# A change to a kernel

A Trainium2 kernel in Tile. Each change is traced through the code before it is run; then its result is given, and at the end why.

## The inputs

From the reference program:

~~~python
D_MODEL = 1024
BATCH = 1
SEQ = 512
DEPTH = 1
CTX_LEN = 256
GRID_W = 64
HEAD_DIM = 128
N_Q_HEADS = D_MODEL // HEAD_DIM
N_KV_HEADS = N_Q_HEADS // 4
GQA_GROUP = N_Q_HEADS // N_KV_HEADS
ROPE_AXIS_DIM = HEAD_DIM // 2
ROPE_THETA = 10000.0
Q_BLOCK = 128
CONV_DIM = D_MODEL
CONV_WIDTH = 31
PEER_HEADS = 8
PEER_N_KEYS = 128
PEER_EXPERTS = PEER_N_KEYS * PEER_N_KEYS
PEER_TOPK = 16
PEER_KEY_DIM = 256
PEER_HALF = PEER_KEY_DIM // 2
PEER_CHUNK = 128
N_MOD = 6
EPS = 1e-6
Q_W = N_Q_HEADS * HEAD_DIM
KV_W = N_KV_HEADS * HEAD_DIM
IN_SPLITS = (Q_W, Q_W + KV_W, Q_W + 2 * KV_W, Q_W + 2 * KV_W + 2 * CONV_DIM, Q_W + 2 * KV_W + 2 * CONV_DIM + D_MODEL)
IN_W = IN_SPLITS[-1] + D_MODEL
HEAD_DIM_2 = 64
MOBA_HEADS = D_MODEL // 128
MOBA_WIDTH = MOBA_HEADS * HEAD_DIM_2
DIFF_HEADS = D_MODEL // 256
DIFF_QK_WIDTH = DIFF_HEADS * 2 * HEAD_DIM_2
DIFF_VDIM = 2 * HEAD_DIM_2
DIFF_WIDTH = DIFF_HEADS * DIFF_VDIM
MIX_WIDTH = MOBA_WIDTH + DIFF_WIDTH
MOBA_BLOCK = 256
def setup_inputs(seed=0):
    out = dict(first_inputs(seed))
    for name, value in second_inputs(seed + 1).items():
        if name != "x":
            out[name + "_2"] = value
    return out
def setup_inputs(seed=0):
    import zlib
    import numpy as np
    out = dict(_drawn_inputs(seed))
    spreads = {}
    factors = {'ctx': 4.842,
     'b_mod': 3.986,
     'norm1_g': 3.053,
     'q_norm_g': 8.0,
     'k_norm_g': 8.0,
     'conv_b': 8.0,
     'conv_ln_g': 2.921,
     'conv_ln_b': 8.0,
     'norm_g_2': 4.241,
     'moba_q_norm_2': 8.0,
     'moba_k_norm_2': 8.0,
     'diff_q_norm_2': 7.897,
     'diff_k_norm_2': 8.0,
     'lambda_q1_2': 4.359,
     'lambda_k1_2': 3.419,
     'lambda_q2_2': 3.068,
     'lambda_k2_2': 8.0,
     'diff_subln_2': 24.776}
    for name, (base, spread) in spreads.items():
        noise = np.random.default_rng([zlib.crc32(name.encode()), seed]).standard_normal(out[name].shape)
        drawn = base * np.exp(spread * noise) if base else spread * noise
        out[name] = __import__('jax').numpy.asarray(drawn.astype(out[name].dtype))
    for name, factor in factors.items():
        out[name] = (out[name] * factor).astype(out[name].dtype)
    return out
~~~

## The kernel

This version passes the check below. Parts that the changes do not touch are left out, as marked.

~~~python
import itertools
import math
from contextlib import ExitStack, contextmanager
import numpy as np
import concourse.bass as bass
import concourse.tile as tile
from concourse import mybir
from concourse._compat import with_exitstack
F32 = mybir.dt.float32
F32R = mybir.dt.float32r
BF16 = mybir.dt.bfloat16
U32 = mybir.dt.uint32
I32 = mybir.dt.int32
AF = mybir.ActivationFunctionType
OP = mybir.AluOpType
AX = mybir.AxisListType
D, T, TC = 1024, 512, 256
KD, NT = 8, 4
EPS = 1e-6
BIG = 3.0e38
ND = 384
NCAND = 80
CST_PAD = 104
@with_exitstack
def block_mixer_kernel(ctx: ExitStack, tc: tile.TileContext, a, out, dbg=None, stop=None):
    nc = tc.nc
    V, S, P, G, SY = nc.vector, nc.scalar, nc.tensor, nc.gpsimd, nc.sync
    cst = ctx.enter_context(tc.tile_pool(name="cst", bufs=1))
    sm = ctx.enter_context(tc.tile_pool(name="sm", bufs=1))
    sb = ctx.enter_context(tc.tile_pool(name="sb", bufs=1))
    ps = [tc.alloc_tile_pool(name="ps", bufs=1, space=bass.MemoryType.PSUM), 2]
    dr = ctx.enter_context(tc.tile_pool(name="dr", bufs=1, space=bass.MemoryType.DRAM))
    def pm(tag="pm"):
        return ps[0].tile([128, 512], F32, name=tag, tag=tag, bufs=ps[1][tag] if isinstance(ps[1], dict) else ps[1])
    turn = itertools.cycle("aab")
    def pd(tag=None):
        tag = tag or next(turn)
        return ps[0].tile([128, 1024], F32, name="pd" + tag, tag="pd" + tag, bufs=2 if tag == "a" else 1)
    @contextmanager
    def behind(n):
        p0 = tc.cur_priority
        tc.cur_priority = p0 + n
        yield
        tc.cur_priority = p0
    def dump(name, ap):
        if dbg is not None and name in dbg:
            SY.dma_start(dbg[name], ap)
    ident = cst.tile([128, 128], F32, name="ident")
    SY.dma_start(ident, a["ident"])
    ones = cst.tile([128, 128], F32, name="ones")
    V.memset(ones, 1.0)
    cols = cst.tile([128, 8, 40], F32, name="cols")
    SY.dma_start(cols, a["cols"])
    bmod = cst.tile([128, 48], F32, name="bmod")
    SY.dma_start(bmod, a["b_mod"])
    cst.tile([128, CST_PAD], F32, name="cst_pad")
    N1G, N2G, CB, LG, LB, FNG, NG2 = (cols[:, :, i] for i in range(7))
    DW = cols[:, :, 7:38]
    def split(hi, lo, src):
        S.activation(hi, src, AF.Copy)
        V.tensor_tensor(lo, src, hi.bitcast(F32), op=OP.subtract)
    def wsplit(src, k, n, raw=None):
        if raw is None:
            raw = sb.tile([128, k, n], F32, name="wraw", tag="wraw", bufs=3)
        SY.dma_start(raw, src)
        hi = sb.tile([128, k, n], F32R, name="whi", tag="whi", bufs=4)
        lo = sb.tile([128, k, n], F32R, name="wlo", tag="wlo", bufs=4)
        split(hi, lo, raw)
        return hi, lo
    def nat(src, jobs):
        for i in range(2):
            hi, lo = wsplit(src[:, 4 * i:4 * i + 4, :], 4, 256)
            for n, (o, x) in enumerate(jobs):
                for k in range(4):
                    (xh, xl), f, l = x(4 * i + k), i + k + n % 2 == 0, 4 * i + k == KD - 1
                    P.matmul(o, xh, hi[:, k, :], start=f, stop=False, skip_group_check=True)
                    P.matmul(o, xh, lo[:, k, :], start=False, stop=False, skip_group_check=True)
                    P.matmul(o, xl, hi[:, k, :], start=False, stop=l, skip_group_check=True)
                if n % 2:
                    yield
    def run(gen):
        for _ in gen:
            pass
    def wfeat(src):
        hi, lo = wsplit(src, KD, 128)
        return lambda k: (hi[:, k, :], lo[:, k, :])
    def mm3(o, lhs, rhs, first=True, last=True):
        (lh, ll), (rh, rl) = lhs, rhs
        P.matmul(o, lh, rh, start=first, stop=False)
        P.matmul(o, lh, rl, start=False, stop=False)
        P.matmul(o, ll, rh, start=False, stop=last)
    def gemm(o, lf, rf, n=KD):
        for k in range(n):
            mm3(o, lf(k), rf(k), k == 0, k == n - 1)
    def rsq(v, n, name):
        r = sm.tile([128, n], F32, name=name + "r", tag="rsq_r", bufs=4)
        t = sm.tile([128, n], F32, name=name + "t", tag="rsq_t", bufs=4)
        S.activation(t, v, AF.Sqrt)
        V.reciprocal(r, t)
        V.tensor_tensor(t, r, r, op=OP.mult)
        V.scalar_tensor_tensor(t, t, -0.5, v, op0=OP.mult, op1=OP.mult)
        V.scalar_tensor_tensor(r, t, 1.5, r, op0=OP.add, op1=OP.mult)
        return r
    def bcast_rows(r, n, p=None):
        if p is None:
            p = pm()
        for t in range(n):
            P.transpose(p[:, t * 128:(t + 1) * 128], r[:, t:t + 1].to_broadcast([128, 128]), ident)
        return p
    def ones_sum(chunks, n, width):
        p = pm()
        for k in range(n):
            P.matmul(p[:, :width], ones, chunks(k), start=k == 0, stop=k == n - 1)
        return p
    def diag(p, n, c, name):
        v = sm.tile([128, n], F32, name=name + "v", tag="diag_v", bufs=4)
        j = sb.tile([128, 128], F32, name=name + "j", tag="diag_j", bufs=2)
        for t in range(n):
            V.tensor_tensor_reduce(out=j, in0=p[:, t * 128:(t + 1) * 128], in1=ident, scale=1.0, scalar=0.0,
                                   op0=OP.mult, op1=OP.add, accum_out=v[:, t:t + 1])
        return v
    def summed(chunks):
        c = [chunks(k) for k in range(2)]
        t = sb.tile([128, 512], F32, name="sum", tag="tmp", bufs=4)[:, :c[0].free_size()]
        V.tensor_tensor(t, c[0], c[1], op=OP.add)
        for k in range(2, KD):
            V.tensor_tensor(t, t, chunks(k), op=OP.add)
        return ones_sum(lambda k: t, 1, c[0].free_size())
    def rstd_rows(xf, width, denom, name, out=None):
        def chunk(k):
            q = sb.tile([128, 512], F32, name="sq", tag="tmp", bufs=4)
            S.activation(q[:, :width], xf(k), AF.Square)
            return q[:, :width]
        p = summed(chunk)
        n = width // 128
        v = diag(p, n, 1.0, name)
        V.tensor_scalar(v, v, 1.0 / denom, EPS, op0=OP.mult, op1=OP.add)
        return bcast_rows(rsq(v, n, name), n, out)
    def normed(xf, width, A, B, hi, lo, rb, keep=None, ks=range(KD)):
        for k in ks:
            t = sb.tile([128, 512], F32, name="nt", tag="tmp", bufs=4)[:, :width]
            V.scalar_tensor_tensor(t, xf(k), A[:, k:k + 1], rb[:, :width], op0=OP.mult, op1=OP.mult)
            h, l = (z[k // 4][:, k % 4, :width] if isinstance(z, list) else z[:, k, :width] for z in (hi, lo))
            if B is None:
                S.activation(h, t, AF.Copy)
                V.tensor_tensor(l, t, h.bitcast(F32), op=OP.subtract)
            else:
# ... lines 148 to 151 left out
    ct = cst.tile([128, KD, 2], F32, name="ct")
    SY.dma_start(ct, a["cT"])
    sc = cst.tile([128, KD, 2], F32, name="silc")
    S.activation(sc, ct, AF.Silu)
    mod = cst.tile([128, 48, 2], F32, name="mod")
    xs = sb.tile([128, KD, T], F32, name="xs", tag="xs")
    pa = tc.alloc_tile_pool(name="pa", bufs=1)
    cx = pa.tile([128, KD, TC], F32, name="cx", tag="acc_b")
    hxh = sb.tile([128, KD, T], F32R, name="hxh", tag="hxh")
    hxl = sb.tile([128, KD, T], F32R, name="hxl", tag="hxl")
    mrow = {}
    fw = {}
    def mod_load(q):
        for i in range(2):
            for s in range(2):
                if q == 2 and s == 0:
                    if i == 0:
                        two = pa.tile([128, 2, 4, 256], F32, name="fw", tag="acc_a")
                    fw[q, s, i] = two[:, i]
                else:
                    tag = ("kth", "ktl")[i] if q == 2 else "qo%d" % (4 * (q == 1) + 2 * s + i)
                    fw[q, s, i] = pa.tile([128, 4, 256], F32, name="fw", tag=tag)
                SY.dma_start(fw[q, s, i], a["w_mod"][4 * s + q][:, 4 * i:4 * i + 4, :])
    def mod_rows(q, bank):
# ... lines 176 to 180 left out
        mrow[q] = pa.tile([2, 512], F32, name="mrow", tag="mrow", bufs=2)
        for z in range(4):
# ... lines 183 to 185 left out
            else:
                S.activation(o, i, AF.Copy)
    def mod_cols(q):
        r = mrow.pop(q)
        p = pm()
        for z in range(4):
            P.matmul(p[:, 2 * z:2 * z + 2], r[:, z * 128:(z + 1) * 128], ident[:2, :2], start=True, stop=True)
        V.tensor_tensor(mod[:, :16].rearrange("p (s c) t -> p s c t", s=2)[:, :, 2 * q:2 * q + 2, :],
                        p[:, :8].rearrange("p (s c t) -> p s c t", s=2, t=2),
                        bmod[:, :16].rearrange("p (s c) -> p s c", s=2)[:, :, 2 * q:2 * q + 2, None].to_broadcast([128, 2, 2, 2]),
                        op=OP.add)
    def mod_col(b, bank):
        r = mrow.pop(b)
        q = bank()
        for c in range(2):
            P.matmul(q[:, 2 * c:2 * c + 2], r[:, c * 128:(c + 1) * 128], ident[:2, :2], start=True, stop=True)
        V.tensor_tensor(mod[:, 2 * b:2 * b + 2, :], q[:, :4].rearrange("p (c t) -> p c t", t=2),
                        bmod[:, 2 * b:2 * b + 2, None].to_broadcast([128, 2, 2]), op=OP.add)
    c_d = dr.tile([128, D], F32, name="c_d")
    crow = []
    def mod_sum(c):
        raw = sb.tile([128, D], F32, name="mraw", tag="wraw", bufs=3)
        SY.dma_start(raw, a["w_modT"][c - 16])
        V.scalar_tensor_tensor(raw, raw, 1.0, crow[0], op0=OP.mult, op1=OP.mult, accum_out=mod[:, c, 0:1])
        if c % 8 == 7:
            V.tensor_tensor(mod[:, c - 7:c + 1, 0], mod[:, c - 7:c + 1, 0], bmod[:, c - 7:c + 1], op=OP.add)
    A1 = cst.tile([128, 2, KD], F32, name="A1")
    rbs = pa.tile([128, T], F32, name="rbs", tag="vf")
    def hx(k, s=slice(0, T)):
        return hxh[:, k, s], hxl[:, k, s]
    rows = pd("b")
    heads0 = [pd("a"), pd("a")]
    FIRST = 0, 8, 1, 9
    raws, wfirst = [], []
    ready = [0] * 4
    def first_load():
        raws.append(sb.tile([128, KD, 128], F32, name="wraw", tag="wraw", bufs=3))
        SY.dma_start(raws[-1], a["w_in_f"][FIRST[len(raws) - 1]])
    def first_split():
        hi = sb.tile([128, KD, 128], F32R, name="whi", tag="whi", bufs=4)
        lo = sb.tile([128, KD, 128], F32R, name="wlo", tag="wlo", bufs=4)
        split(hi, lo, raws[len(wfirst)])
        wfirst.append((hi, lo))
    def first_block(n, upto):
        o = heads0[n // 2][:, n % 2 * 512:n % 2 * 512 + 512]
        for k in range(ready[n], upto):
            mm3(o, [z[:, k, :] for z in wfirst[n]], hx(k), k == 0, k == KD - 1)
        ready[n] = upto
    def mod_scale(q):
        mod_cols(q)
        ks = slice(2 * q, 2 * q + 2)
        for j in range(2):
            V.scalar_tensor_tensor(A1[:, j, ks], mod[:, 8 + 2 * q:10 + 2 * q, j], 1.0, N1G[:, ks], op0=OP.add, op1=OP.mult)
        nt = {}
        for k in range(2 * q, 2 * q + 2):
            nt[k] = sb.tile([128, 512], F32, name="nt", tag="tmp", bufs=4)
            V.scalar_tensor_tensor(nt[k], xs[:, k, :], A1[:, 0, k:k + 1], rbs, op0=OP.mult, op1=OP.mult)
        for k in nt:
            S.activation(hxh[:, k, :], nt[k], AF.Identity, bias=mod[:, k:k + 1, 0])
        for k in nt:
            V.scalar_tensor_tensor(hxl[:, k, :], nt[k], mod[:, k:k + 1, 0], hxh[:, k, :].bitcast(F32), op0=OP.add, op1=OP.subtract)
    man = tc.manual_schedule()
    man.__enter__()
    for k in range(0, KD, 2):
        SY.dma_start(xs[:, k:k + 2, :], a["xT"][:, k:k + 2, :])
    mod_load(0)
    mod_load(1)
    first_load()
    first_load()
    mod_load(2)
    def square(k):
        z = sb.tile([128, 512], F32, name="sq", tag="tmp", bufs=4)
        S.activation(z, xs[:, k, :], AF.Square)
        return z
    v = diag(summed(square), NT, 1.0, "n1")
    V.tensor_scalar(v, v, 1.0 / D, EPS, op0=OP.mult, op1=OP.add)
    r = rsq(v, NT, "n1")
    mod_rows(0, rows[:, :512])
    first_load()
    mod_load(3)
    S.activation(rbs, bcast_rows(r, NT), AF.Copy)
    mod_scale(0)
    mod_rows(1, rows[:, 512:])
    mod_scale(1)
    first_split()
    first_split()
    for n in range(2):
        first_block(n, 4)
    first_load()
    mod_rows(2, rows[:, :512])
    mod_scale(2)
    first_split()
    first_block(2, 4)
    for n in range(3):
        first_block(n, 6)
    first_split()
    mod_rows(3, rows[:, 512:])
    mod_scale(3)
    first_block(3, 6)
    for n in range(4):
        first_block(n, 8)
    man.__exit__(None, None, None)
    kth = pa.tile([128, 2, 768], F32R, name="kth")
    ktl = pa.tile([128, 2, 768], F32R, name="ktl")
    vf = pa.tile([128, 6, 256], F32, name="vf")
    rope = pa.tile([128, 2, NT, 128], F32, name="rope", tag="qn", bufs=2)
    SY.dma_start(rope, a["rope"])
    xa = sb.tile([128, 8, 512], F32, name="xa", tag="xs")
    gq = xa[:, 7, :].rearrange("p (a b) -> p a b", a=4)
    SY.dma_start(gq, a["qk_g"])
    tabs = []
    for i in range(2):
        if i == 0:
            tb = pa.tile([128, 2, NT, 128], F32, name="tabq", tag="cb")
        else:
            tb = xa[:, 2:4, :].rearrange("p j (t d) -> p j t d", t=NT)
        for j in range(2):
            V.scalar_tensor_tensor(tb[:, j], rope[:, j], 128.0 ** -0.5 if i == 0 else 1.0,
                                   gq[:, None, 2 * i + j, :].to_broadcast([128, NT, 128]), op0=OP.mult, op1=OP.mult)
        tabs.append(tb)
    def tok(src, t):
        return lambda k: src(k, slice(t * 128, t * 128 + 128))
    def head_block(pp, ntile, tab, dst, gain=None):
        sq = sb.tile([128, 128], F32, name="hsq", tag="diag_j", bufs=2)
        ss = sm.tile([128, ntile * 2], F32, name="hss", tag="hss", bufs=2)
        qn = pa.tile([128, ntile, 2, 128], F32, name="qn", tag="qn", bufs=2)
        for t in range(ntile):
            for h in range(2):
                S.activation(sq, pp[:, t, h * 128:h * 128 + 128], AF.Square, accum_out=ss[:, t * 2 + h:t * 2 + h + 1])
        V.tensor_scalar(ss, ss, 1.0 / 128, EPS, op0=OP.mult, op1=OP.add)
        r = rsq(ss, ntile * 2, "hr")
        for t in range(ntile):
            for h in range(2):
                S.activation(qn[:, t, h, :], pp[:, t, h * 128:h * 128 + 128],
                             AF.Copy, scale=r[:, t * 2 + h:t * 2 + h + 1])
        if gain is None:
            m = xa[:, 4:6, :].rearrange("p a (b h d) -> p (a b) h d", h=2, d=128)
            s4, d4 = (z.rearrange("p t h (x y i) -> p t h x y i", x=2, y=2) for z in (qn, m))
            t4 = tab[:, 1].rearrange("p t (x y i) -> p t x y i", x=2, y=2)
            for h in range(2):
                for x in range(2):
                    V.tensor_tensor(d4[:, :, h, x], s4[:, :, h, x, ::-1, :], t4[:, :, x], op=OP.mult)
            V.tensor_tensor(qn, qn, tab[:, 0, :, None, :].to_broadcast([128, NT, 2, 128]), op=OP.mult)
            V.tensor_tensor(qn, qn, m, op=OP.add)
        else:
            V.tensor_tensor(qn, qn, gain, op=OP.mult)
        yield
        for h in range(2):
            p = pm()
            for t in range(ntile):
                P.transpose(p[:, t * 128:(t + 1) * 128], qn[:, t, h, :], ident)
            hi, lo = dst(h)
            split(hi, lo, p[:, :ntile * 128])
    def hc(k, s):
        return hch[k // 4][:, k % 4, s], hcl[k // 4][:, k % 4, s]
    def p4():
        return pd().rearrange("p (t n) -> p t n", n=256)
    qo = [None] * 8
    def qtile(h):
        if qo[h] is None:
            qo[h] = pa.tile([128, 2, T], F32R, name="qo%d" % h, tag="qo%d" % h)
        return qo[h][:, 0, :], qo[h][:, 1, :]
    PAD = 15
    ac = []
    acc = [None] * KD
    sig_d = dr.tile([128, 16, T], F32, name="sig_d")
    g = pa.tile([128, KD, T + 2 * PAD + 2], F32, name="g", tag="g")
    V.memset(g[:, :, :PAD], 0.0)
    V.memset(g[:, :, T + PAD:], 0.0)
    def feat(src, rhs, p=None):
        if p is None:
            p = pm()
        gemm(p, wfeat(src), rhs)
        return p
    CONV_FIRST = 2
    def conv_pair(b):
        for c in range(2):
            j = 2 * b + c
            if b == 0:
                p_a, p = heads0[c][:, :512], heads0[c][:, 512:]
            else:
                pp = pd("b") if j == 2 else pd()
                p_a = feat(a["w_in_f"][j], hx, pp[:, :512])
                p = feat(a["w_in_f"][8 + j], hx, pp[:, 512:])
            t = sb.tile([128, 512], F32, name="sgb", tag="tmp", bufs=4)
            S.activation(t, p, AF.Sigmoid)
            V.tensor_tensor(g[:, j, PAD:PAD + T], p_a, t, op=OP.mult)
            if j % 4 == 0:
                ac.append(pa.tile([128, 4, T], F32, name="acc", tag="acc_" + "ab"[j // 4]))
            acc[j] = ac[j // 4][:, j % 4, :]
            with behind(2500):
                V.tensor_scalar(acc[j], g[:, j, 0:T], DW[:, j, 0:1], CB[:, j:j + 1], op0=OP.mult, op1=OP.add)
                for i in range(1, 31):
                    V.scalar_tensor_tensor(acc[j], g[:, j, i:i + T], DW[:, j, i:i + 1], acc[j], op0=OP.mult, op1=OP.add)
    for b in range(CONV_FIRST):
        conv_pair(b)
    SY.dma_start(cx, a["ctxT"])
    rbc = rstd_rows(lambda k: cx[:, k, :], TC, D, "nc")
    hch, hcl = ([pa.tile([128, 4, TC], F32R, name="hc" + z, tag="qo%d" % (n + i)) for i in range(2)] for z, n in (("h", 4), ("l", 6)))
    normed(lambda k: cx[:, k, :], TC, A1[:, 1], mod[:, 0:8, 1], hch, hcl, rbc)
    cb = sb.tile([128, D], F32, name="cb", tag="wraw", bufs=3)
    SY.dma_start(cb, a["c_row"])
    S.activation(cb, cb, AF.Silu)
    SY.dma_start(c_d, cb)
    px, pk = p4(), p4()
    run(nat(a["w_in_n"][4], [(px[:, t, :], tok(hx, t)) for t in range(NT)] + [(pk[:, t, :], tok(hc, t)) for t in range(2)]))
    turns = [head_block(px, NT, tabs[1], lambda h: (kth[:, h, :T], ktl[:, h, :T])),
             head_block(pk, 2, None, lambda h: (kth[:, h, T:], ktl[:, h, T:]),
                        gain=gq[:, None, None, 2, :].to_broadcast([128, 2, 2, 128]))]
    for z in turns:
        next(z)
    px, pk = p4(), p4()
    run(nat(a["w_in_n"][5], [(px[:, t, :], tok(hx, t)) for t in range(NT)] + [(pk[:, t, :], tok(hc, t)) for t in range(2)]))
    S.activation(vf[:, :NT, :], px, AF.Copy)
    S.activation(vf[:, NT:, :], pk[:, :2, :], AF.Copy)
    for z in turns:
        run(z)
    def gate(j):
        pp = pd()[:, :512]
        p = feat(a["w_in_f"][16 + j], hx, pp)
        t = sb.tile([128, 512], F32, name="sgg", tag="tmp", bufs=4)
        S.activation(t, p, AF.Sigmoid)
        SY.dma_start(sig_d[:, j, :], t)
    for b in range(4):
        px = p4()
        run(nat(a["w_in_n"][b], [(px[:, t, :], tok(hx, t)) for t in range(NT)]))
        z = head_block(px, NT, tabs[0], lambda h: qtile(2 * b + h))
        next(z)
        if CONV_FIRST + b < 4:
            conv_pair(CONV_FIRST + b)
        else:
            n = 16 // CONV_FIRST
            j0 = (b + CONV_FIRST - 4) * n
            for j in range(j0, j0 + n - 2 * (b == 3)):
                gate(j)
        run(z)
    pT = sb.tile([128, 2, 6, 256], F32, name="pT", tag="hxh")
    oT = [None] * 8
    po = [None] * 8
    ln = {}
    def att_scores(i):
        h, qt = divmod(i, NT)
        q, kv = qo[h], h // 4
        s = pd("a")
        for n0, n1 in ((0, 512), (512, 768)):
            mm3(s[:, n0:n1], (q[:, 0, qt * 128:qt * 128 + 128], q[:, 1, qt * 128:qt * 128 + 128]),
                (kth[:, kv, n0:n1], ktl[:, kv, n0:n1]))
        st = sm.tile([128, 4], F32, name="ast", tag="ast", bufs=8)
        V.tensor_reduce(st[:, 0:1], s[:, :768], axis=AX.X, op=OP.max, negate=True)
        e = xa[:, 2 * (i % 3):2 * (i % 3) + 2, :].rearrange("p a b -> p (a b)")[:, :768]
        S.activation(e, s[:, :768], AF.Exp, bias=st[:, 0:1], accum_out=st[:, 1:2])
        V.reciprocal(st[:, 2:3], st[:, 1:2])
        if i % 2:
            S.activation(e, e, AF.Copy, scale=st[:, 2:3])
        else:
            V.tensor_scalar(e, e, st[:, 2:3], None, op0=OP.mult)
        return e
    def att_turn(i, e):
        qh, q2 = divmod(i % NT, 2)
        p = pd("b")[:, :768]
        for c in range(6):
            P.transpose(p[:, c * 128:c * 128 + 128], e[:, c * 128:c * 128 + 128], ident)
        S.activation(pT[:, qh, :, q2 * 128:q2 * 128 + 128], p.rearrange("p (c q) -> p c q", c=6), AF.Copy)
    def att_out(i, c0):
        h, qh = i // NT, i % NT // 2
        kv = h // 4
        if qh == 0 and c0 == 0:
            po[h] = pm()
        for c in range(c0, c0 + 3):
            P.matmul(po[h][:, qh * 256:qh * 256 + 256], vf[:, c, kv * 128:kv * 128 + 128], pT[:, qh, c, :],
                     start=c == 0, stop=c == 5)
        if qh == 1 and c0 == 3:
            o = pa.tile([128, 2, T], F32R, name="ot%d" % h, tag="qo%d" % h)
            split(o[:, 0, :], o[:, 1, :], po[h])
            oT[h] = o
    def conv_norm(stage):
        if stage == 0:
            ln["mu"] = xa[:, 6, :]
            S.activation(ln["mu"], summed(lambda k: acc[k]), AF.Copy, scale=1.0 / D)
        if stage == 1:
            for k in range(KD):
                V.tensor_tensor(acc[k], acc[k], ln["mu"], op=OP.subtract)
            ln["r"] = rstd_rows(lambda k: acc[k], T, D, "ln")
        if stage == 2:
            for k in range(KD):
                V.tensor_tensor(acc[k], acc[k], ln["r"], op=OP.mult)
    crow.append(pa.tile([128, D], F32, name="crow", tag="cb"))
    SY.dma_start(crow[0], c_d)
    NI = 8 * NT
    LN_AT = 31, 33, 34
    SILU_AT = 3
    e = {i: att_scores(i) for i in range(2)}
    for j in range(14, 16):
        gate(j)
    for i in range(NI):
        if i + 2 < NI:
            e[i + 2] = att_scores(i + 2)
        if i >= 3:
            att_out(*((i - 2, 0) if i % 2 else (i - 3, 3)))
        att_turn(i, e.pop(i))
        if i in LN_AT:
            conv_norm(LN_AT.index(i))
    att_out(NI - 3, 3)
    for c in (0, 3):
        att_out(NI - 1, c)
    cah = pa.tile([128, KD, T], F32R, name="cah", tag="g")
    cal = sb.tile([128, KD, T], F32R, name="cal", tag="xs")
    def gate_in(n):
        sg = pa.tile([128, T], F32, name="sg", tag="qn", bufs=2)
        SY.dma_start(sg, sig_d[:, n, :])
        return sg
    mg = [pa.tile([128, 3, T], F32, name="mg" + z, tag=z) for z in ("kth", "ktl", "vf")]
    for j in range(KD):
        sg = gate_in(j)
        if j % 2 == 0:
            pp = pd()
        p = feat(a["w_attn_o"][j], lambda k: (oT[k][:, 0, :], oT[k][:, 1, :]), pp[:, j % 2 * 512:j % 2 * 512 + 512])
        V.tensor_tensor(mg[j // 3][:, j % 3, :], p, sg, op=OP.mult)
        if NI + j in LN_AT:
            conv_norm(LN_AT.index(NI + j))
        if j >= SILU_AT:
            for k in range((j - SILU_AT) * KD // (KD - SILU_AT), (j + 1 - SILU_AT) * KD // (KD - SILU_AT)):
                S.activation(acc[k], acc[k], AF.Silu, scale=LG[:, k:k + 1], bias=LB[:, k:k + 1])
                split(cah[:, k, :], cal[:, k, :], acc[k])
        mod_sum(16 + j)
    mgh = sb.tile([128, KD, T], F32R, name="mgh", tag="hxh")
    mgl = sb.tile([128, KD, T], F32R, name="mgl", tag="hxl")
    for j in range(KD):
        sg = gate_in(8 + j)
        if j % 2 == 0:
            pp = pd()
        p = feat(a["w_conv_o"][j], lambda k: (cah[:, k, :], cal[:, k, :]), pp[:, j % 2 * 512:j % 2 * 512 + 512])
        t = sb.tile([128, 512], F32, name="m1", tag="tmp", bufs=4)
        V.tensor_tensor(t, p, sg, op=OP.mult)
        V.tensor_tensor(t, t, mg[j // 3][:, j % 3, :], op=OP.add)
        split(mgh[:, j, :], mgl[:, j, :], t)
        mod_sum(24 + j)
    xs = sb.tile([128, KD, T], F32, name="xs", tag="xs")
    SY.dma_start(xs, a["xT"])
    for j in range(KD):
        if j % 2 == 0:
            pp = pd()
        p = feat(a["w_out"][j], lambda k: (mgh[:, k, :], mgl[:, k, :]), pp[:, j % 2 * 512:j % 2 * 512 + 512])
        V.scalar_tensor_tensor(xs[:, j, :], p, mod[:, 16 + j, 0:1], xs[:, j, :], op0=OP.mult, op1=OP.add)
        mod_sum(32 + j)
    pa.release()
    dump("xs1", xs)
    if stop == "A":
        return
    A2 = cst.tile([128, KD], F32, name="A2")
    V.tensor_scalar(A2, mod[:, 32:40, 0], 1.0, None, op0=OP.add)
    V.tensor_tensor(A2, A2, N2G, op=OP.mult)
    hxh = sb.tile([128, KD, T], F32R, name="h2h", tag="hxh")
    hxl = sb.tile([128, KD, T], F32R, name="h2l", tag="hxl")
    pb = tc.alloc_tile_pool(name="pb", bufs=1)
    xn = pb.tile([128, D], F32, name="xn", tag="xn")
    xs_d = dr.tile([128, KD, T], F32, name="xs_d")
    def keep0(k, t):
        f = sb.tile([128, 512], F32, name="h2f", tag="tmp", bufs=4)
        V.tensor_scalar(f[:, :128], t[:, :128], mod[:, 24 + k:25 + k, 0], None, op0=OP.add)
        p = pm()
        P.transpose(p[:, :128], f[:, :128], ident)
        S.activation(xn[:, k * 128:k * 128 + 128], p[:, :128], AF.Copy)
    with behind(300):
        for b in range(20, 24):
            if b % 2 == 0:
                raw = pb.tile([128, 2, KD, 256], F32, name="mraw", tag="ring", bufs=2)
                SY.dma_start(raw, a["w_mod"][b:b + 2].rearrange("b p k n -> p b k n"))
            p = pd()
            for k in range(KD):
                P.matmul(p[:2, :256], sc[:, k, :], raw[:, b % 2, k, :], start=k == 0, stop=k == KD - 1)
            mrow[b] = pb.tile([2, 256], F32, name="mrow", tag="gn", bufs=5)
            S.activation(mrow[b], p[:2, :256], AF.Copy)
            if b > 20:
                mod_col(b - 1, pd)
        mod_col(23, pd)
    rb = rstd_rows(lambda k: xs[:, k, :], T, D, "n2")
    dump("mod", mod)
    normed(lambda k: xs[:, k, :], T, A2, mod[:, 24:32, 0], hxh, hxl, rb, keep=keep0)
    SY.dma_start(xs_d, xs)
    dump("hx2", xn)
    s16 = pb.tile([128, 8, 2, NT, 16], F32, name="s16", tag="oh_a")
    i16 = pb.tile([128, 8, 2, NT, 16], U32, name="i16", tag="oh_b")
    wgt = pb.tile([128, NT, 8, 16], F32, name="wgt")
    pos = pb.tile([128, NT, 8, 16], U32, name="pos")
    eid = pb.tile([128, 128], I32, name="eid")
    iota = cst.tile([128, 128], F32, name="iota")
    SY.dma_start(iota, a["iota"])
    def hx2(k, s=slice(0, T)):
        return hxh[:, k, s], hxl[:, k, s]
    xt = sb.tile([128, KD, T], F32, name="xt", tag="xs")
    def scores(h):
        kk = sb.tile([128, 2, 128], F32, name="keys", tag="keys", bufs=2)
        SY.dma_start(kk, a["keys"][h])
        pp = pd()
        for z in range(2):
            p = feat(a["wq"][2 * h + z], hx2, pp[:, z * 512:z * 512 + 512])
            qT = sb.tile([128, T], F32, name="qT", tag="tmp", bufs=4)
            S.activation(qT, p, AF.Copy)
            p = pm()
            for t in range(NT):
                P.matmul(p[:, t * 128:t * 128 + 128], qT[:, t * 128:t * 128 + 128], kk[:, z, :], start=True, stop=True)
            s, s2 = xt[:, 4 + 2 * z], xt[:, 5 + 2 * z]
            S.activation(s, p, AF.Copy)
            for t in range(NT):
                ts = slice(t * 128, t * 128 + 128)
                sv, iv = s16[:, h, z, t], i16[:, h, z, t]
                V.max(sv[:, 0:8], s[:, ts])
                V.max_index(iv[:, 0:8], sv[:, 0:8], s[:, ts])
                V.match_replace(s2[:, ts], sv[:, 0:8], s[:, ts], -BIG)
                V.max(sv[:, 8:16], s2[:, ts])
                V.max_index(iv[:, 8:16], sv[:, 8:16], s2[:, ts])
        c, c2 = (xt[:, 2 * (h % 2) + i, :NT * NCAND].rearrange("p (t n) -> p t n", t=NT) for i in range(2))
        s1, s2 = s16[:, h, 0], s16[:, h, 1]
        V.tensor_tensor(c[:, :, 0:16], s2, s1[:, :, 0:1].to_broadcast([128, NT, 16]), op=OP.add)
        V.tensor_tensor(c[:, :, 16:72].rearrange("p t (x y) -> p t x y", y=8), s2[:, :, None, 0:8].to_broadcast([128, NT, 7, 8]),
                        s1[:, :, 1:8, None].to_broadcast([128, NT, 7, 8]), op=OP.add)
        V.tensor_tensor(c[:, :, 72:80], s1[:, :, 8:16], s2[:, :, 0:1].to_broadcast([128, NT, 8]), op=OP.add)
        for t in range(NT):
            b, i = wgt[:, t, h], pos[:, t, h]
            V.max(b[:, 0:8], c[:, t])
            V.max_index(i[:, 0:8], b[:, 0:8], c[:, t])
            V.match_replace(c2[:, t], b[:, 0:8], c[:, t], -BIG)
            V.max(b[:, 8:16], c2[:, t])
            V.max_index(i[:, 8:16], b[:, 8:16], c2[:, t])
    NE = 128
    TB = 32
    N_SCORE, N_DECODE, N_BUILD, N_LAST = 1, (2, 1), 1, 3
    PRE = 8 * N_SCORE + 4 * sum(N_DECODE) + ND // TB * N_BUILD + N_LAST
    HELD, AHEAD = 13, 4
    early = list(range(AHEAD)) + [AHEAD + (p + 1) * (NE - AHEAD) // (PRE - AHEAD) - 1 for p in range(PRE - AHEAD)]
    gs, us, vs_, aa = {}, {}, {}, {}
    g_d = dr.tile([PRE - HELD, 128, ND], F32, name="g_d")
    def prep_u(j):
        us[j] = wsplit(a["peer_uT"][j], KD, 128)
    def held():
        return pb.tile([128, ND], F32, name="gp", bufs=HELD)
    def first(j):
        uh, ul = us.pop(j)
        p = pm()
        for k in range(KD):
            mm3(p[:, :ND], (uh[:, k, :], ul[:, k, :]), (hxh[:, k, 128:], hxl[:, k, 128:]), k == 0, k == KD - 1)
        n = early.index(j) if j in early else PRE
        g_ = held() if n < HELD else pb.tile([128, ND], F32, name="gn", bufs=5)
        S.activation(g_, p[:, :ND], AF.Gelu)
        if HELD <= n < PRE:
            SY.dma_start(g_d[n - HELD], g_)
        else:
            gs[j] = g_
    todo_e = list(early)
    def ahead(n):
        for _ in range(n):
            j = todo_e.pop(0)
            prep_u(j)
            first(j)
    for h in range(8):
        scores(h)
        ahead(N_SCORE)
    idxT = pb.tile([128, 3, ND], F32, name="idxT")
    rank = cst.tile([128, 16, 8], BF16, name="rank")
    V.tensor_copy(rank, iota[:, :16, None].to_broadcast([128, 16, 8]))
    def flat(ap):
        return ap.rearrange("p a b -> p (a b)")
    def heads(ap):
        return ap.rearrange("p (h k) -> p h k", k=16)
    def decode(t):
        wt = wgt[:, t]
        V.tensor_tensor(wt[:, :, 1:], wt[:, :, 1:], wt[:, :, 0:1].to_broadcast([128, 8, 15]), op=OP.subtract)
        V.memset(wt[:, :, 0:1], 0.0)
        S.activation(wt, wt, AF.Exp)
        sm_ = sm.tile([128, 8], F32, name="wsum", tag="hss", bufs=2)
        V.tensor_reduce(sm_, wt, axis=AX.X, op=OP.add)
        V.reciprocal(sm_, sm_)
        V.tensor_tensor(wt, wt, sm_[:, :, None].to_broadcast([128, 8, 16]), op=OP.mult)
        x = flat(xt[:, 0:4, :])
        ps_ = flat(pos[:, t])
        pa_, pb_ = (x[:, i * 128:i * 128 + 128].bitcast(U32) for i in range(2))
        r1, r2, m = (x[:, i * 128:i * 128 + 128] for i in range(2, 5))
        rk = x[:, 640:768].bitcast(BF16).rearrange("p (z k h) -> p z k h", z=2, h=8)
        V.tensor_scalar(pa_, ps_, 3, None, op0=OP.logical_shift_right)
        V.tensor_scalar(pb_, ps_, 7, None, op0=OP.bitwise_and)
        V.scalar_tensor_tensor(m, pa_, 9.0, pb_, op0=OP.is_ge, op1=OP.mult)
        V.tensor_scalar(r1, pa_, -1.0, 0.0, op0=OP.add, op1=OP.max)
        V.tensor_tensor(rk[:, 0].rearrange("p k h -> p h k"), heads(r1), heads(m), op=OP.add)
        V.tensor_tensor(r2, pb_, m, op=OP.subtract)
        V.tensor_scalar(m, pa_, 1.0, 8.0, op0=OP.is_equal, op1=OP.mult)
        V.tensor_tensor(rk[:, 1].rearrange("p k h -> p h k"), heads(r2), heads(m), op=OP.add)
        fi = x[:, 768:896].bitcast(BF16).rearrange("p (z r h) -> p z r h", z=2, h=8)
        V.tensor_copy(fi.rearrange("p z r h -> p h z r"), i16[:, :, :, t, :])
        ii = x[:, 1024:1280].rearrange("p (z n) -> p z n", z=2)
        for z in range(2):
            oh = flat(xt[:, 4 + 2 * z:6 + 2 * z, :]).bitcast(BF16).rearrange("p (r k h) -> p r k h", r=16, h=8)
            V.tensor_tensor(oh, rk[:, z, None].to_broadcast([128, 16, 16, 8]),
                            rank[:, :, None, :].to_broadcast([128, 16, 16, 8]), op=OP.is_equal)
            V.tensor_tensor(oh, oh, fi[:, z, :, None, :].to_broadcast([128, 16, 16, 8]), op=OP.mult)
            for n in (8, 4, 2):
                V.tensor_tensor(oh[:, :n], oh[:, :n], oh[:, n:2 * n], op=OP.add)
            V.tensor_tensor(heads(ii[:, z]).rearrange("p h k -> p k h"), oh[:, 0], oh[:, 1], op=OP.add)
            ahead(N_DECODE[z])
        wf = wt.rearrange("p h k -> p (h k)")
        if t == 0:
            V.scalar_tensor_tensor(eid, ii[:, 1], 128.0, ii[:, 0], op0=OP.mult, op1=OP.add)
            return wf
        p = pm()
        for i, src in enumerate((ii[:, 0], ii[:, 1], wf)):
            P.transpose(p[:, i * 128:i * 128 + 128], src, ident)
        S.activation(idxT[:, :, (t - 1) * 128:t * 128], p[:, :384].rearrange("p (i t) -> p i t", i=3), AF.Copy)
    wcur = {}
    WG = 4
    TO, TI, TA = 8, 4, 4
    w_d = dr.tile([ND // TB, 128, 128, TB], F32, name="w_d")
# ... lines 697 to 700 left out
    def build_start():
        V.tensor_copy(keyrow, iota[:, :, None].to_broadcast([128, 128, TI]))
        V.tensor_copy(tok_i, idxT[:, 1])
        ohb.append([pb.tile([128, TO, 128], F32, name="o" + g_, tag=g_) for g_ in ("oh_a", "oh_b")])
        ohb.append([flat(xt[:, 2 * i:2 * i + 2, :]).rearrange("p (t i) -> p t i", t=TO) for i in range(2)])
        for i in range(2):
            eqs.append(spare[:, 1024 * (i + 1):1024 * (i + 2)].rearrange("p (g i t) -> p g i t", i=128, t=TI))
    def build_w(b):
        w = pb.tile([128, 128, TB], F32, name="wst", tag="ring", bufs=2)
        for c0 in range(b * TB, b * TB + TB, TO):
# ... lines 711 to 716 left out
            for q in range(TA):
                S.activation(o1[:, q], eq[:, q // TI, :, q % TI], AF.Copy, scale=idxT[:, 2, c0 + q:c0 + q + 1])
            V.tensor_tensor(o1[:, TA:], eq[:, TA // TI, :, TA % TI:].rearrange("p i t -> p t i"),
                            idxT[:, 2, c0 + TA:c0 + TO, None].to_broadcast([128, TO - TA, 128]), op=OP.mult)
# ... lines 721 to 723 left out
            q0 = c0 - b * TB
            S.activation(w[:, :, q0:q0 + TO], p.rearrange("p (q i) -> p i q", q=TO), AF.Copy)
        if b == ND // TB - 1:
            wcur[0] = pb.tile([128, ND // TB, WG, TB], F32, name="wcur", bufs=2)
# ... lines 728 to 731 left out
    def load_w(g_):
        wcur[g_] = pb.tile([128, ND // TB, WG, TB], F32, name="wcur", bufs=2)
        SY.dma_start(wcur[g_], w_d[:, :, g_ * WG:g_ * WG + WG, :].rearrange("b p i t -> p b i t"))
    def prep_v(j):
        raw = sb.tile([128, D], F32, name="vraw", tag="wraw", bufs=3)
        SY.dma_start(raw, a["peer_uv"][j * 128:j * 128 + 128, D:])
        vh_ = sb.tile([128, D], F32R, name="vvh", tag="whi", bufs=4)
        vl_ = sb.tile([128, D], F32R, name="vvl", tag="wlo", bufs=4)
        split(vh_, vl_, raw)
        vs_[j] = vh_, vl_
    def prep_a(j):
        g_ = gs.pop(j)
        g3 = g_.rearrange("p (b t) -> p b t", t=TB)
        V.tensor_tensor(g3, g3, wcur[j // WG][:, :, j % WG, :], op=OP.mult)
        ah = pb.tile([128, ND], F32R, name="ah", bufs=2)
        al = pb.tile([128, ND], F32R, name="al", bufs=2)
        split(ah, al, g_)
        aa[j] = ah, al
    def second(j):
        if j == 0:
            for t in range(3):
                yp.append(pd())
        (vh_, vl_), (ah, al) = vs_.pop(j), aa.pop(j)
        for t in range(3):
            for n, (x, v) in enumerate(((ah, vh_), (ah, vl_), (al, vh_))):
                for d in range(2):
                    P.matmul(yp[t][:, d * 512:d * 512 + 512], x[:, t * 128:t * 128 + 128], v[:, d * 512:d * 512 + 512],
                             start=j == 0 and n == 0, stop=j == NE - 1 and n == 2)
    y0 = xt[:, 4:6, :].rearrange("p a b -> p (a b)")
    junk = xt[:, 6:8, :].rearrange("p a b -> p (a b)")
    zz = pb.tile([128, 2, 128], F32, name="zz")
    ring = {}
    def gather(s_):
        if s_ % 2 == 0:
            ring[0] = pb.tile([128, 2, 2 * D], F32, name="uv", tag="ring", bufs=2)
        uv = ring[0][:, s_ % 2, :]
        G.indirect_dma_start(out=uv, out_offset=None, in_=a["peer_uv"],
                             in_offset=bass.IndirectOffsetOnAxis(ap=eid[:, s_:s_ + 1], axis=0))
        zs, cs = zz[:, 0, s_:s_ + 1], zz[:, 1, s_:s_ + 1]
        V.scalar_tensor_tensor(junk, uv[:, :D], 1.0, xn, op0=OP.mult, op1=OP.mult, accum_out=zs)
        return uv, zs, cs
# ... lines 773 to 790 left out
    END = NE - 11
    prep_u(late_u[0])
    def add_row(s_):
        uv, zs, cs = rows.pop(s_)
        S.activation(zs, zs, AF.Gelu)
        S.activation(cs, zs, AF.Copy, scale=w0[:, s_:s_ + 1])
        V.scalar_tensor_tensor(y0, uv[:, D:], cs, y0, op0=OP.mult, op1=OP.add)
    man = tc.manual_schedule()
    man.__enter__()
    for j in range(NE):
# ... lines 801 to 822 left out
        if n_g == 128 and todo:
            add_row(127)
            y0s = pb.tile([128, D], F32, name="y0s", tag="xn")
            S.activation(y0s, y0, AF.Copy)
            xs = sb.tile([128, KD, T], F32, name="xs", tag="xs")
            back = list(range(KD))
# ... lines 829 to 836 left out
    for t in range(3):
        y = pb.tile([128, D], F32, name="ysb%d" % t, tag="ring" if t < 2 else "wcur", bufs=2)
        if t == 1:
            V.tensor_copy(y, yp[t])
        else:
            S.activation(y, yp[t], AF.Copy)
        ys.append(y)
        dump("y%d" % (t + 1), y)
    ps[0].release()
    ps[:] = [tc.alloc_tile_pool(name="pq", bufs=1, space=bass.MemoryType.PSUM), {"pm": 3, "s": 2, "t": 2, "o": 1}]
    G2 = cst.tile([128, KD], F32, name="G2")
    V.tensor_tensor(G2, FNG, NG2, op=OP.mult)
    pA = pm("o")
    acc2 = pb.tile([128, 512], F32, name="acc2", tag="oh_a")
    yT = {}
    def y_turn(k):
        yT[k] = pm("s")
        for t in range(NT):
            P.transpose(yT[k][:, t * 128:t * 128 + 128], ys[t][:, k * 128:k * 128 + 128], ident)
    YA = ps[1]["s"]
    for k in range(YA):
        y_turn(k)
    for k in range(KD):
# ... lines 860 to 863 left out
        q = sb.tile([128, 512], F32, name="sqa", tag="tmp", bufs=4)
# ... lines 865 to 868 left out
        else:
            q = sb.tile([128, 512], F32, name="sqb", tag="tmp", bufs=4)
# ... lines 871 to 887 left out
    hxh = sb.tile([128, KD, T], F32R, name="h3h", tag="hxh")
    hxl = sb.tile([128, KD, T], F32R, name="h3l", tag="hxl")
    for k in range(KD):
        t = sb.tile([128, 512], F32, name="h3t", tag="tmp", bufs=4)
        V.scalar_tensor_tensor(t, xs[:, k, :], G2[:, k:k + 1], rb, op0=OP.mult, op1=OP.mult)
        split(hxh[:, k, :], hxl[:, k, :], t)
    pc = tc.alloc_tile_pool(name="pc", bufs=1)
    x3_d = dr.tile([128, KD, T], F32, name="x3_d")
# ... lines 896 to 900 left out
    def hx3(k, s=slice(0, T)):
        return hxh[:, k, s], hxl[:, k, s]
    g64 = cst.tile([128, 5], F32, name="g64")
    SY.dma_start(g64, a["g64"])
    lm = cst.tile([64, 4], F32, name="lm")
    SY.dma_start(lm, a["lamb"])
    sub = cst.tile([128, 1], F32, name="sub")
    V.tensor_scalar(sub, g64[:, 4:5], 0.8, None, op0=OP.mult)
    lq = cst.tile([64, 2], F32, name="lq")
# ... lines 910 to 912 left out
    lam = cst.tile([128, 3], F32, name="lam")
# ... lines 914 to 916 left out
    LAM = lam[:, 2:3]
    dump("lam", lam)
    qk, vs, gate = {}, {}, {}
    LAST_TAGS = "s", "s", "t", "t", "o", "pm", "pm", "pm"
    p4x_tag = ["pm", "s"]
    def p4x():
        tag = p4x_tag[0]
        p4x_tag.append(p4x_tag.pop(0))
        p = [pm(tag), pm(tag)]
        return p, [(p[t // 2][:, t % 2 * 256:t % 2 * 256 + 256], tok(hx3, t)) for t in range(NT)]
    def head64(nm, b, base, gcol):
        pp, jobs = p4x()
        yield from nat(a["w_in_2n"][base + b], jobs)
        q2 = pc.tile([128, 2, 2, T], F32R, name=nm + "T", tag="T_%s%d" % (nm[1], b))
        qk[nm, b] = q2
        ss = sm.tile([128, 16], F32, name="ss64", tag="hss", bufs=2)
        for t2 in range(2):
            sq = sb.tile([128, 512], F32, name="sq64", tag="tmp", bufs=4)
# ... lines 935 to 939 left out
        for t2 in range(2):
            q = sb.tile([128, 512], F32, name="qn64", tag="tmp", bufs=4)
            V.tensor_tensor(q.rearrange("p (h d) -> p h d", d=64), pp[t2].rearrange("p (h d) -> p h d", d=64),
                            r[:, 8 * t2:8 * t2 + 8, None].to_broadcast([128, 8, 64]), op=OP.mult)
            qn.append(q)
        late.append((nm, q2, qn, gcol))
    late = []
    def turn64():
        while late:
            nm, q2, qn, gcol = late.pop(0)
            for t2 in range(2):
# ... lines 951 to 957 left out
                p3 = p2.rearrange("p (c q) -> p c q", c=2)
                S.activation(hi, p3, AF.Copy, scale=g64[:, gcol:gcol + 1])
                V.scalar_tensor_tensor(lo, p3, g64[:, gcol:gcol + 1], hi.bitcast(F32), op0=OP.mult, op1=OP.subtract)
    def vals(nm, b, base):
        pp, jobs = p4x()
        yield from nat(a["w_in_2n"][base + b], jobs)
        v = pc.tile([128, NT, 256], F32, name=nm + "s", tag="T_v%d" % b)
        vs[nm, b] = v
        for t2 in range(2):
            S.activation(v[:, 2 * t2:2 * t2 + 2, :], pp[t2].rearrange("p (t n) -> p t n", t=2), AF.Copy)
    def gates(j):
        w = wfeat(a["w_in_2f"][j])
        p = pm()
        for k in range(KD):
            mm3(p, w(k), hx3(k), k == 0, k == KD - 1)
            if k == 3:
                yield
        gate[j] = pc.tile([128, T], F32, name="gate%d" % j, tag="gate%d" % (j % 4))
        S.activation(gate[j], p, AF.Silu)
        yield
    cpt = pc.tile([128, 2, NT, T], F32, name="cpt")
    def both(kind, j, qt, btab):
# ... lines 980 to 989 left out
        for half in range(2):
            st = sm.tile([128, 4], F32, name="ast", tag="ast", bufs=8)
            e = pc.tile([128, 512], F32, name="e2", tag="e2", bufs=8)
            V.tensor_tensor_reduce(out=e[:, :w_], in0=s[half][:, :w_], in1=btab[half][:, 512 - w_:], scale=-0.125, scalar=BIG,
                                   op0=OP.add, op1=OP.min, accum_out=st[:, 0:1])
            r_.append((e, st))
        for e, st in r_:
            S.activation(e[:, :w_], e[:, :w_], AF.Exp, scale=-1.0, bias=st[:, 0:1], accum_out=st[:, 1:2])
            V.reciprocal(st[:, 2:3], st[:, 1:2])
        return r_, w_
    def slope(i):
        b = pc.tile([128, 512], F32, name="bias", tag="bias", bufs=4)
        SY.dma_start(b, a["alibi"][i])
        return b
# ... lines 1004 to 1018 left out
    def turn(u, es):
        kind, j, qt = u
        n = qt + 1
        for i, e in enumerate(es):
            p = pm("t")
            for c in range(n):
                P.transpose(p[:, c * 128:c * 128 + 128], e[:, c * 128:c * 128 + 128], ident)
            S.activation(cpt[:, (i + (kind == "d") * j) % 2, :n, qt * 128:qt * 128 + 128],
                         p[:, :n * 128].rearrange("p (c q) -> p c q", q=128), AF.Copy)
    def pv(kind, j):
        v = vs[kind + "v", j // 2][:, :, j % 2 * 128:j % 2 * 128 + 128]
        o = pm("o")
        for c in range(NT):
            if kind == "d":
                P.matmul(o[:, c * 128:], v[:, c, :], cpt[:, j % 2, c, c * 128:], start=c == 0, stop=c == NT - 1)
                continue
            for half in range(2):
                r = slice(half * 64, half * 64 + 64)
                P.matmul(o[r, c * 128:], v[:, c, r], cpt[:, half, c, c * 128:], start=c == 0, stop=c == NT - 1)
        return o
    def finish(kind, h):
        o = pv(kind, h)
        if kind == "m":
            t = sb.tile([128, 512], F32, name="mo", tag="tmp", bufs=4)
# ... lines 1043 to 1045 left out
        t = sb.tile([128, 512], F32, name="do", tag="tmp", bufs=4)
        S.activation(t, o, AF.Copy)
        sq = sb.tile([128, 512], F32, name="dsq", tag="tmp", bufs=4)
        S.activation(sq, t, AF.Square)
# ... lines 1050 to 1055 left out
        if h == 0:
            m = pc.tile([128, 2, T], F32R, name="mxd0")
        else:
            if h == 1:
                mxd["rest"] = sb.tile([128, 3, 2, T], F32R, name="mxd", tag="hxh")
# ... lines 1061 to 1063 left out
    def chain(*gens):
        for g_ in gens:
            for n, _ in enumerate(g_):
                if n == 1:
                    turn64()
                yield
        turn64()
    mxm = sb.tile([128, 2, 4, T], F32R, name="mxm", tag="xs")
# ... lines 1072 to 1074 left out
    def mixed(k):
        return (mxm[:, 0, k, :], mxm[:, 1, k, :]) if k < 4 else (mxd[k - 4][:, 0, :], mxd[k - 4][:, 1, :])
    def part_out(j):
        if j % 4 == 0:
            part[j // 4] = pc.tile([128, 4, T], F32, name="part%d" % j, tag="T_%s0" % "qk"[j // 4])
            SY.dma_start(part[j // 4], x3_d[:, j:j + 4, :])
        hi, lo = wsplit(a["w_out_2"][j][:, :6, :], 6, 128)
        p = pm()
        for k in range(6):
            mm3(p, (hi[:, k, :], lo[:, k, :]), mixed(k), k == 0, k == 5)
        V.tensor_tensor(part[j // 4][:, j % 4, :], p, part[j // 4][:, j % 4, :], op=OP.add)
        yield
# ... lines 1087 to 1093 left out
    L = 2
# ... lines 1095 to 1118 left out
    for i in range(2):
        raw = sb.tile([128, 4, 2, 128], F32, name="wraw", tag="wraw", bufs=3)
        SY.dma_start(raw, a["w_out_2"][4 * i:4 * i + 4, :, 6:, :].rearrange("j p k n -> p j k n"))
        hi = sb.tile([128, 4, 2, 128], F32R, name="whi", tag="whi", bufs=4)
        lo = sb.tile([128, 4, 2, 128], F32R, name="wlo", tag="wlo", bufs=4)
        split(hi, lo, raw)
        last_w += [(hi[:, c], lo[:, c]) for c in range(4)]
    for k in range(2):
        for j in range(KD):
            if k == 0:
                last_p.append(pm(LAST_TAGS[j]))
            hi, lo = last_w[j]
            mm3(last_p[j], (hi[:, k, :], lo[:, k, :]), mixed(6 + k), k == 0, k == 1)
            if k == 1:
                o = pc.tile([128, 512], F32, name="o", tag="e2", bufs=8)
# ... lines 1134 to 1137 left out
def _consts():
# ... lines 1139 to 1141 left out
    c["iota"] = np.tile(np.arange(128, dtype=f), (128, 1))
# ... lines 1143 to 1152 left out
    for h in range(8):
        al.append(np.where(k <= p, 8.0 * 2.0 ** -(h + 1) * (k - p), -8e30))
    c["alibi"] = np.stack(al).astype(f)
    return c
def _blk(w, n):
    k, m = w.shape
    return w.reshape(KD, 128, m // n, n).transpose(2, 1, 0, 3)
def _cols(v):
    return v.reshape(-1, 128).T
def _swap(g):
    return g.reshape(2, 2, 32)[:, ::-1].reshape(128)
def _pack(i):
# ... lines 1165 to 1197 left out
    g = [np.tile(i[n][0], 2) for n in ("moba_q_norm_2", "moba_k_norm_2", "diff_q_norm_2", "diff_k_norm_2")]
# ... lines 1199 to 1201 left out
def kernel(**inputs):
# ... lines 1203 to 1206 left out
    aps = {n: nc.dram_tensor(f"in_{n}", v.shape, mybir.dt.from_np(v.dtype), kind="ExternalInput").ap()
           for n, v in arrays.items()}
    o = nc.dram_tensor("out_0_dram", (128, KD, T), F32, kind="ExternalOutput").ap()
# ... lines 1210 to 1215 left out
~~~

## The check

Each version is built for the chip and then run in the instruction-level simulator with its race detector on. The run must end, and the outputs must be finite and agree with the reference within bounds. A version can fail by a data race, a semaphore race, a deadlock, NaN or inf, wrong values, a read of memory that it has not written, or a refusal by the build. The simulator fills memory that was never written with NaN and refuses most reads of bytes that still belong to an earlier tile. Tile gives a tile its slot at its first write; tiles of one tag take their slots in the order in which the code first writes them, while other ready work may be reordered; a deadlock over slots is found when the kernel is built.

## Change 1, to the kernel above

~~~diff
--- before.py
+++ after.py
@@ -423,6 +423,7 @@
     oT = [None] * 8
     po = [None] * 8
     ln = {}
+    stat = [None]
     def att_scores(i):
         h, qt = divmod(i, NT)
         q, kv = qo[h], h // 4
@@ -435,6 +436,7 @@
         e = xa[:, 2 * (i % 3):2 * (i % 3) + 2, :].rearrange("p a b -> p (a b)")[:, :768]
         S.activation(e, s[:, :768], AF.Exp, bias=st[:, 0:1], accum_out=st[:, 1:2])
         V.reciprocal(st[:, 2:3], st[:, 1:2])
+        stat[0] = st
         if i % 2:
             S.activation(e, e, AF.Copy, scale=st[:, 2:3])
         else:
@@ -469,8 +471,6 @@
         if stage == 2:
             for k in range(KD):
                 V.tensor_tensor(acc[k], acc[k], ln["r"], op=OP.mult)
-    crow.append(pa.tile([128, D], F32, name="crow", tag="cb"))
-    SY.dma_start(crow[0], c_d)
     NI = 8 * NT
     LN_AT = 31, 33, 34
     SILU_AT = 3
@@ -485,6 +485,11 @@
         att_turn(i, e.pop(i))
         if i in LN_AT:
             conv_norm(LN_AT.index(i))
+        if i == 24:
+            gated = pa.tile([128, 256], F32, name="gated", tag="cb")
+            S.activation(gated[:, :4], stat[0], AF.Copy)
+            crow.append(pa.tile([128, D], F32, name="crow", tag="cb"))
+            SY.dma_start(crow[0], c_d)
     att_out(NI - 3, 3)
     for c in (0, 3):
         att_out(NI - 1, c)
~~~

### Trace

1. The diff, hunk by hunk.
   - Hunk 1 adds the Python list `stat = [None]`.
   - Hunk 2 stores the `st` handle (pool `sm`, tag `ast`, 8 slots, shape [128, 4]) after the reciprocal.
   - Hunk 3 removes the early `crow` tile (pool `pa`, tag `cb`) and its load from `c_d`.
   - Hunk 4, at `i == 24`, makes `gated` [128, 256] on tag `cb`, copies `stat[0]` into its first four columns on ScalarE, then makes `crow` on the same tag and loads it.

2. Which handle does `stat[0]` hold at the copy? Before the loop, `att_scores(0)` and `att_scores(1)` run. Trip i=0 calls `att_scores(2)`, trip 12 calls `att_scores(14)`, trip 24 calls `att_scores(26)`, and the last call is `att_scores(31)` at i=29. The block sits at the end of trip 24, so the handle is the statistics tile of score 26. Counting `ast` tiles from 0, that is number 26, slot 26 mod 8 = 2 if slots rotate. The next claimant of that slot would be number 34, and attention stops at 31; in any case a later reuse of the slot waits for this read, so the handle is not stale when it is read.

3. Does tag `cb` wait in a circle? Its order is now `tabq`, `gated`, `crow`, in one slot. `tabq` is last read as `tabs[0]` by `head_block` in `for b in range(4)`, in the part before `next(z)` returns, and all of that precedes attention. `gated` is first written by the copy, which needs only `st` 26. `crow` is first written by its DMA after the copy, the only access to `gated`. Nothing the copy needs waits on `crow`, so the chain runs forward and the slot question closes.

4. Size of the slot: `tabq` is 2·4·128·4 = 4096 bytes, `gated` is 1024 and `crow` is 1024·4 = 4096. The maximum for the tag stays at 4096, so no space is added. `stat` is a Python object and takes none.

5. Who reads `crow` and when? The reader is `mod_sum`: `V.scalar_tensor_tensor(raw, raw, 1.0, crow[0], ...)`. Its first call is `mod_sum(16 + j)` in the `w_attn_o` loop, after the attention loop. By then `crow.append` has run once, at i=24, so index 0 exists. The DMA fills all 1024 columns, as `c_d` is [128, D]. `c_d` itself was written by `SY.dma_start(c_d, cb)` much earlier. The Trainium skill's DMA page says a shared queue does not order two DMAs where the second reads the first's bytes. Here Tile tracks the write and read of `c_d` and places the semaphore wait, whichever position the load has.

6. Legality of the new instruction: ScalarE reads an SBUF fp32 [128, 4] and writes an SBUF fp32 [128, 4]. Both start aligned and the shapes agree. No PSUM bank is involved. A later reuse of the `ast` slot waits for this read as for any accessor.

7. Are all four columns of `st` written? The lines that write it are:
   - `V.tensor_reduce(st[:, 0:1], ...)`, column 0.
   - `accum_out=st[:, 1:2]` of the Exp, column 1.
   - `V.reciprocal(st[:, 2:3], st[:, 1:2])`, column 2.

   The normalisation that follows only reads `st[:, 2:3]`. Column 3 has no writer in `att_scores`. The copy takes `stat[0]` unsliced, hence columns 0 to 3, so it reads 4 bytes per partition that this tile never received.

8. Could an earlier owner have put finite bytes there? Tag `ast` is used before this point only by `att_scores`, with the same three columns, so tiles 2, 10 and 18 left column 3 alone too. Pool `sm` is opened at the start with `bufs=1` and its other tags (`rsq_r`, `rsq_t`, `diag_v`, `hss`) own separate slots. The `ast` tiles in `both` come much later. No memset covers `st`. Even if older bytes lay there, they would belong to an earlier tile, which the simulator also refuses.

9. Does the old code ever touch column 3? In `att_scores` its reads are `bias=st[:, 0:1]`, `st[:, 1:2]` and `st[:, 2:3]`, all sliced. The unsliced read exists only in the new line. Schedule does not matter: no instruction anywhere supplies the column.

10. Would the bad value reach an output? `gated` is never read, and `crow` overwrites the whole slot by DMA before `mod_sum`. The outputs would therefore stay right, and the fault lies in the read itself. NaN also lands in `gated[:, 3]`, but only as the consequence of that read.

11. Weighing: slot order, sizes, the load of `crow` and operand legality all close. What remains is certain on every schedule: `S.activation(gated[:, :4], stat[0], AF.Copy)` reads the unwritten fourth column. The forecast is a failure as a read of never-written memory, met during attention. A report as NaN on the way is the second possibility. The left-out bodies do not affect this read.

Verdict before the run: it reads memory that it has not written, or goes out of bounds (chance of passing: 4 in 100).

### Result

The version read memory that it had not written, or went out of bounds.

~~~text
RuntimeError: Attempt to read data for sbuf tensor ast_3417 (id: 320) accessed memory that's partially uninitialized
~~~

## Trying a fix

Step 7 found this fault: `ast_3417` is a [128, 4] statistics tile of tag `ast`, partially uninitialized because column 3 has no writer, and the unsliced `stat[0]` in the copy reads it. The repair limits the copy to the three written columns.

~~~diff
--- before.py
+++ after.py
@@ -488,5 +488,5 @@
         if i == 24:
             gated = pa.tile([128, 256], F32, name="gated", tag="cb")
-            S.activation(gated[:, :4], stat[0], AF.Copy)
+            S.activation(gated[:, :3], stat[0][:, :3], AF.Copy)
             crow.append(pa.tile([128, D], F32, name="crow", tag="cb"))
             SY.dma_start(crow[0], c_d)
~~~

The copy now reads only columns 0 to 2 of score 26, written by the reduce, the Exp accumulator and the reciprocal. It still gates the slot of `cb`, so `crow` is loaded after it as the change intended. No tile, size or tag order changes. The remaining risk is a fault later in the run that the first one hid, such as the order of the `c_d` load; steps 3 and 5 argue against one. Chance of passing: 94 in 100.

The patched version passed the check.

The run confirms that columns 0 to 2 are written when the copy reads them, and that no later fault was hidden; the patched version was not run on a chip. The patch cures the fault by removing the read of column 3. It adds no order and gives up nothing of the change: the copy still depends on `st`, and `crow` still follows `gated` on tag `cb`. No other printed line reads an `ast` tile unsliced.

## Why change 1 failed

The deciding rule is that a ScalarE read like this copy's fails if any byte it covers was never written; it comes from the check's description and the printed message. Before the change, column slices on every access to `st` protected these lines.

By the code only the checker objects. The stray word would go to `gated[:, 3]`, which nothing reads, and the `crow` DMA then overwrites the slot. A chip run of this version: not run.

The trace in hindsight. Step 7 decided it, by counting the written columns of `st` against the unsliced operand, and step 9 confirmed that the older reads are all sliced. The patched version keeps the tag order `tabq`, `gated`, `crow` and the late load of `crow`, so the doubts of steps 3 to 5 about a slot cycle, size and readiness are settled for the simulator. Step 11 held NaN as a second possibility; the read itself was refused. The last sentence of step 10 did not hold in this run: the error came at the attempt to read, so no NaN is shown to have reached `gated[:, 3]`. The verdict on this read did not rest on left-out lines.

To carry over. When a change adds a read, compare every byte that the operand covers with what has been written to that tile; an unsliced operand covers the tile's full declared shape, even if older code touches only slices of it.
